# A change to a kernel

A Trainium2 kernel in Tile for eight cores. Each change is traced through the code before it is run; then its result is given, and at the end why.

## The inputs

From the reference program:

~~~python
D_MODEL = 1024
BATCH = 1
SEQ = 256
DEPTH = 1
MLA_HEADS = 8
MLA_Q_LORA = 384
MLA_KV_LORA = 256
MLA_DN = 64
MLA_DR = 32
MLA_DV = 64
ROPE_THETA = 10000.0
Q_BLOCK = 128
SSM_HEADS = 16
SSM_HEAD_DIM = 64
SSM_D_INNER = SSM_HEADS * SSM_HEAD_DIM
SSM_GROUPS = 4
SSM_STATE = 64
SSM_CONV = 5
SSM_CHUNK = 128
SSM_CONV_DIM = SSM_D_INNER + 2 * SSM_GROUPS * SSM_STATE
CNV_CH = 512
CNV_WIDTH = 31
N_EXPERTS = 32
TOP_K = 4
D_FF = 1024
SWIGLU_LIMIT = 7.0
SWIGLU_ALPHA = 1.702
MOE_BLOCK = 128
DN_ALPHA = (2 * DEPTH) ** 0.25
DN_BETA = (8 * DEPTH) ** -0.25
IN_SIZES = (MLA_Q_LORA, MLA_KV_LORA, MLA_DR,
            SSM_D_INNER, SSM_CONV_DIM, 2 * SSM_HEADS,
            CNV_CH, CNV_CH,
            3 * D_MODEL)
N_IN = sum(IN_SIZES)
kernel_name = "hybrid_mla_ssd_conformer_moe_deepnorm"
~~~

The reference program's inputs, by name, type and shape, before any split over the cores:

~~~text
x: bfloat16 [1, 256, 1024]
w_in: bfloat16 [1, 1024, 7360]
b_in: bfloat16 [1, 7360]
mla_q_norm: bfloat16 [1, 384]
mla_kv_norm: bfloat16 [1, 256]
mla_w_uq: bfloat16 [1, 384, 768]
mla_w_ukv: bfloat16 [1, 256, 1024]
w_br_attn: bfloat16 [1, 512, 1024]
ssm_conv_w: bfloat16 [1, 5, 1536]
ssm_conv_b: bfloat16 [1, 1536]
ssm_dt_bias: bfloat16 [1, 2, 16]
ssm_a_log: bfloat16 [1, 2, 16]
ssm_d: bfloat16 [1, 16]
ssm_norm: bfloat16 [1, 1024]
w_br_ssm: bfloat16 [1, 1024, 1024]
cnv_dw_w: bfloat16 [1, 31, 512]
cnv_dw_b: bfloat16 [1, 512]
cnv_ln_g: bfloat16 [1, 512]
cnv_ln_b: bfloat16 [1, 512]
w_br_conv: bfloat16 [1, 512, 1024]
b_br_conv: bfloat16 [1, 1024]
w_out: bfloat16 [1, 1024, 1024]
ln1_g: bfloat16 [1, 1024]
ln1_b: bfloat16 [1, 1024]
router_w: bfloat16 [1, 1024, 32]
router_b: bfloat16 [1, 32]
moe_w_gate_up: bfloat16 [1, 32, 1024, 2048]
moe_b_gate_up: bfloat16 [1, 32, 2048]
moe_w_down: bfloat16 [1, 32, 1024, 1024]
moe_b_down: bfloat16 [1, 32, 1024]
ln2_g: bfloat16 [1, 1024]
ln2_b: bfloat16 [1, 1024]
~~~

## The kernel

This version passes the check below. Parts that the changes do not touch are left out, as marked.

~~~python
import ml_dtypes
import numpy as np
import concourse.bass as bass
from concourse import mybir
BF = mybir.dt.bfloat16
F32 = mybir.dt.float32
H = mybir.dt.float16
I32 = mybir.dt.int32
ALU = mybir.AluOpType
ACT = mybir.ActivationFunctionType
AX = mybir.AxisListType
EIGHT = ("core_a", "core_b", "hbm")
GROUPS = [list(range(8))]
ALPHA = 2.0 ** 0.25
C = 96
def input_shard_spec():
    s = EIGHT
    return {
        "mla_q_norm": (None, s), "mla_kv_norm": (None, s),
        "mla_w_uq": (None, None, s), "mla_w_ukv": (None, None, s),
        "w_br_attn": (None, None, s), "w_br_ssm": (None, None, s), "w_br_conv": (None, None, s),
        "ssm_dt_bias": (None, None, s), "ssm_a_log": (None, None, s), "ssm_d": (None, s), "ssm_norm": (None, s),
        "cnv_dw_w": (None, None, s), "cnv_dw_b": (None, s), "cnv_ln_g": (None, s), "cnv_ln_b": (None, s),
        "b_br_conv": (None, s), "w_out": (None, None, s),
        "moe_w_gate_up": (None, s, None, None), "moe_b_gate_up": (None, s, None),
        "moe_w_down": (None, s, None, None), "moe_b_down": (None, s, None),
    }
# ... lines 28 to 38 left out
    pos = (np.arange(256)[:, None] * 10000.0 ** (-np.arange(0, 32, 2) / 32.0)[None, :]).astype(np.float32)
# ... lines 40 to 47 left out
def kernel(tc, ins, outs):
    nc = tc.nc
    v, sc, gp, pe, sy = nc.vector, nc.scalar, nc.gpsimd, nc.tensor, nc.sync
# ... lines 51 to 54 left out
    pid_v = v.partition_id()
    win = ins["w_in"][0].rearrange("(k p) n -> p k n", p=128)
    b_in = ins["b_in"]
    def mm(out, l, r, first, last):
        return pe.matmul(out, lhsT=l, rhs=r, start=first, stop=last)
    def gather(out, src):
        with tc.collective(replica_groups=GROUPS, shared_outs=[out[:]], sems=1) as cc:
            (r,) = cc.sems
            inc = cc.remote_dma_broadcast_einops(out[:], src[:], remote_sem=r, repeat="R p f -> S p R f")
            cc.wait_inc(r, inc, acquire=[out[:]])
    def payload(pool, n, name, tag=""):
        snd = pool.tile([128, n], I32, name=name + "s")
        rcv = pool.tile([128, 8, n], I32, name=name + "r", tag=tag or name + "r")
        return snd, rcv
    wp = tc.alloc_tile_pool(name="wp", bufs=2)
    cp = tc.alloc_tile_pool(name="cp", bufs=1)
    pp = tc.alloc_tile_pool(name="pp", bufs=8, space=bass.MemoryType.PSUM)
    psum = [pp]
    def ps(shape, dt=F32, name="ps", tag="ps"):
        return psum[-1].tile(shape, dt, name=name, tag=tag)
    def warm(n, l, r):
        o = ps([128, 512], name="warm")
        for _ in range(n):
            mm(o[:], l, r, True, True)
    wgu, wdn = {}, {}
    def expert_tiles(e, pool):
        wgu[e] = pool.tile([128, 8, 2048], BF, name=f"wgu{e}", tag="wgu")
        wdn[e] = pool.tile([128, 8, 1024], BF, name=f"wdn{e}", tag="wdn")
    stream = []
    def paced(dst, src):
        d = sy.dma_start(out=dst, in_=src)
        shape = dst.shape
        size, run = 2, 2 * shape[-1]
        for n in shape:
            size *= n
        cost = size / (330e3 if run >= 512 else 180e3)
        k, tot = len(stream) - 1, 0.0
        while k >= 0 and tot < 2.4:
            tot += stream[k][1]
            k -= 1
        if k >= 0:
            tc.add_manual_dep(d.ins, stream[k][0].ins.name,
                              mybir.DependencyInfo(mybir.DependencyClass.Sync, mybir.DependencyReason.DATA),
                              reason="load stream depth")
        stream.append((d, cost))
    def load_gu(e):
        src = ins["moe_w_gate_up"][0, e].rearrange("(k p) n -> p k n", p=128)
        for k in range(8):
            for n in range(2):
                paced(wgu[e][:, k, n * 1024:n * 1024 + 1024], src[:, k, n * 1024:n * 1024 + 1024])
                if later:
                    row(*later.pop(0), sy)
    def load_dn(e):
        src = ins["moe_w_down"][0, e].rearrange("(k p) n -> p k n", p=128)
        for k in range(8):
            paced(wdn[e][:, k, :], src[:, k, :])
    cb = cp.tile([128, 896], BF, name="cb")
    cf = cp.tile([128, 128], F32, name="cf")
    ident = cp.tile([128, 128], F32, name="ident")
    identb, triu, tril, triu_s = (cb[:, 128 * q:128 * q + 128] for q in range(4))
    iota = cb[:, 512:512 + C]
    negu, negl = cb[:, 640:768], cb[:, 768:896]
    onesb = cp.tile([128, 128], BF, name="onesb")
    half = cp.tile([128, 16], F32, name="half")
    lnb = cp.tile([128, 2, 128], F32, name="lnb")
    vrd = cp.tile([32, 128], BF, name="vrd")
    x1own = cp.tile([128, 2, 128], F32, name="x1own")
    g4w = cp.tile([128, 8, 204], I32, name="g4w")
    g4 = g4w[:].bitcast(BF)
    cst = cp.tile([128, 2, 32], F32, name="cst")
    gbc = cp.tile([128, 16], F32, name="gbc")
    bgc = cp.tile([128, 64], F32, name="bgc")
    bgr = cp.tile([64, 128], BF, name="bgr")
    bdn = cp.tile([4, 1024], BF, name="bdn")
    identh = cp.tile([128, 128], H, name="identh")
    pb = tc.alloc_tile_pool(name="pb", bufs=1, side="right")
    p1 = tc.alloc_tile_pool(name="p1", bufs=1)
    def T(shape, dt, name, tag=""):
        return p1.tile(shape, dt, name=name, tag=tag or name)
    def B(shape, dt, name, tag=""):
        return pb.tile(shape, dt, name=name, tag=tag or name)
    sc.preload_act_table_set("natural_log_exp_and_others")
    xsb = T([128, 2, 1024], BF, "xsb", tag="tga")
    xv = ins["x"][0].rearrange("(t p) d -> p t d", p=128)
    sy.dma_start(out=xsb[:, 0, :], in_=xv[:, 0, :])
    sc.dma_start(out=cb[:, 0:128], in_=cb_d[:, 0:128])
    sc.dma_start(out=xsb[:, 1, :], in_=xv[:, 1, :])
    wc = T([128, 8, 96], BF, "wc")
    paced(wc[:, :, 0:48], win[:, :, bass.ds(pid * 48, 48)])
    paced(wc[:, :, 64:96], win[:, :, bass.ds(pid * 32 + 384, 32)])
    vra = T([128, 128], BF, "vra")
    vrb = T([128, 128], BF, "vrb")
    vrc = B([128, 128], BF, "vrc")
    for q in (vra[:], vrb[:], vrc[:]):
        gp.memset(q, 0.0)
    grp_g = pid_g // 2
    grp = pid // 2
    def row(dst, src, eng=None):
        (eng or gp).dma_start(out=dst, in_=src)
    row(vra[0:1, 0:48], b_in[0:1, bass.ds(pid * 48, 48)], sy)
    row(vra[0:1, 64:96], b_in[0:1, bass.ds(pid * 32 + 384, 32)], sy)
    row(vra[1:2, 0:48], ins["mla_q_norm"][0:1, :])
    row(vra[1:2, 64:96], ins["mla_kv_norm"][0:1, :])
# ... lines 158 to 162 left out
    sc.dma_start(out=cb[:, 128:896], in_=cb_d[:, 128:896])
    wdk = T([128, 8, 64], BF, "wdk")
    paced(wdk[:, :, 0:32], win[:, :, 640:672])
    paced(wdk[:, :, 32:64], win[:, :, 3232:3264])
    wag = T([128, 8, 2, 64], BF, "wag")
    paced(wag[:, :, 1, :], win[:, :, bass.ds(pid * 64 + 3776, 64)])
# ... lines 169 to 186 left out
    wbc = T([128, 8, 128], BF, "wbc", tag="d")
    paced(wbc[:, :, 0:64], win[:, :, bass.ds(grp * 64 + 2720, 64)])
    paced(wbc[:, :, 64:128], win[:, :, bass.ds(grp * 64 + 2976, 64)])
    row(vrb[9:10, :], ins["ssm_norm"][0:1, :], sy)
    row(vrb[10:11, 64:128], ins["cnv_ln_g"][0:1, :], sy)
    row(vrb[11:12, 64:128], ins["cnv_ln_b"][0:1, :], sy)
    row(cf[:], cf_d[:], sy)
    wqk = T([128, 8, 224], BF, "wqk")
    v.memset(wqk[:], 0.0)
    paced(wqk[0:48, :, 0:96], ins["mla_w_uq"][0].rearrange("(r p) f -> p r f", p=48))
    paced(wqk[64:96, :, 96:224], ins["mla_w_ukv"][0].rearrange("(r p) f -> p r f", p=32))
    wz = T([128, 8, 128], BF, "wz", tag="e")
    paced(wz[:], win[:, :, bass.ds(pid * 128 + 672, 128)])
    row(vrc[0:3, :], b_in[0:1, 4288:7360].rearrange("o (r c) -> (o r) c", c=1024)[:, bass.ds(pid * 128, 128)], sy)
    row(vrc[3:4, :], ins["b_br_conv"][0:1, :], sy)
    wg = B([128, 8, 3, 128], BF, "wg", tag="f")
    for j in range(3):
        paced(wg[:, :, j, :], win[:, :, bass.ds(pid * 128 + 4288 + 1024 * j, 128)])
    wb = B([128, 8, 128], BF, "wb")
    paced(wb[0:64], ins["w_br_attn"][0].rearrange("(r p) f -> p r f", p=64))
    paced(wb[64:128], ins["w_br_conv"][0].rearrange("(r p) f -> p r f", p=64))
    wbs = B([128, 8, 128], BF, "wbs")
    paced(wbs[:], ins["w_br_ssm"][0].rearrange("(r p) f -> p r f", p=128))
    wo = B([128, 8, 128], BF, "wo")
    paced(wo[:], ins["w_out"][0].rearrange("(r p) f -> p r f", p=128))
    xown = B([128, 2, 128], BF, "xown")
    paced(xown[:], xv[:, :, bass.ds(pid * 128, 128)])
    rwv = ins["router_w"][0].rearrange("(r p) e -> p r e", p=128)
    rwb = B([128, 8, 32], BF, "rwb")
    paced(rwb[:], rwv)
    rwo = B([128, 32], BF, "rwo")
    paced(rwo[:], ins["router_w"][0][bass.ds(pid * 128, 128), :])
    later = [(vrc[4:5, :], ins["ln1_g"][0:1, bass.ds(pid * 128, 128)]),
             (vrc[5:6, :], ins["ln1_b"][0:1, bass.ds(pid * 128, 128)]),
             (vrc[8:9, 0:32], ins["router_b"][0:1, :]),
             (vrd[0:8, :], ins["ln1_g"][0].rearrange("(r p) -> r p", p=128)),
             (vrd[8:16, :], ins["ln1_b"][0].rearrange("(r p) -> r p", p=128)),
             (vrd[16:24, :], ins["ln2_g"][0].rearrange("(r p) -> r p", p=128)),
             (vrd[24:32, :], ins["ln2_b"][0].rearrange("(r p) -> r p", p=128)),
             (bgr[:], ins["moe_b_gate_up"][0].rearrange("e (c p) -> (e c) p", p=128)),
             (bdn[:], ins["moe_b_down"][0])]
    for e in range(2):
        expert_tiles(e, wp)
        load_gu(e)
        load_dn(e)
    def bcast(out, vr_, r, c0, n, first, last):
        return mm(out, identb[:, r:r + 1].to_broadcast([128, 128]), vr_[:, c0:c0 + n], first, last)
    def bcast_k(out, vr_, r):
        return mm(out, identb[0:32, r:r + 1].to_broadcast([32, 128]), vr_[:, :], True, True)
    def colbias(out, vr_, r, c0, m, n, first, last):
        return mm(out, vr_[:, c0:c0 + m], identb[:, r:r + 1].to_broadcast([128, n]), first, last)
    v.memset(onesb[:], 1.0)
    v.memset(half[:], -0.5)
    v.memset(wc[:, :, 48:64], 0.0)
    v.tensor_copy(out=identh[:], in_=identb)
    ii = T([128, 64], BF, "ii")
    v.tensor_copy(out=ii[0:64, :], in_=identb[0:64, 0:64])
    v.tensor_copy(out=ii[64:128, :], in_=identb[64:128, 64:128])
    order1 = tc.manual_schedule(engines={mybir.EngineType.PE})
    order1.__enter__()
    xT = T([128, 8, 256], BF, "xT")
    for h in range(2):
        px = ps([128, 4, 256], BF)
        for k in range(4):
            for t in range(2):
                kk = 4 * h + k
                pe.transpose(out=px[:, k, t * 128:(t + 1) * 128], in_=xsb[:, t, kk * 128:(kk + 1) * 128], identity=identb)
        if h == 0:
            v.tensor_copy(out=xT[:, 0:4, :], in_=px[:])
        else:
            sc.copy(out=xT[:, 4:8, :], in_=px[:])
    def proj(w, m=128, last=True):
        o = ps([128, 256])
        for k in range(8):
            mm(o[0:m, :], w(k), xT[:, k, :], k == 0, last and k == 7)
        return o
    pay0w, cew = payload(p1, 132, "pay0")
    pay0, ce = pay0w[:].bitcast(H), cew[:].bitcast(H)
    gp.memset(pay0w[96:128, 0:128], 0)
    csq = T([96, 256], BF, "csq")
    pc = proj(lambda k: wc[:, k, :], 96)
    pva = ps([128, 128], BF)
    pe.transpose(out=pva[:], in_=vra[:], identity=identb)
    va = T([128, 2], F32, "va")
    v.tensor_copy(out=va[:], in_=pva[:, 0:2])
    sc.activation(out=csq[:], in_=pc[0:96, :], func=ACT.Square, bias=va[0:96, 0:1])
    v.tensor_scalar(out=pay0[0:96, 0:256], in0=pc[0:96, :], scalar1=va[0:96, 0:1], scalar2=va[0:96, 1:2],
                    op0=ALU.add, op1=ALU.mult)
# ... lines 275 to 291 left out
    sc.activation(out=nA[:], in_=dtb[:, 4:8], func=ACT.Exp)
# ... lines 293 to 301 left out
    sc.activation(out=dneg[:], in_=dneg[:], func=ACT.Exp)
    sc.activation(out=dneg[:], in_=dneg[:], func=ACT.Ln, bias=1.0)
# ... lines 304 to 309 left out
    sc.activation(out=ldt[:], in_=dt[:], func=ACT.Ln)
    abc = T([128, 2, 4, 128], H, "abc")
    gp.tensor_copy(out=abc[:].rearrange("p a b c -> p (a b) c"),
                   in_=av[:].rearrange("p a b -> p (a b)").unsqueeze(2).to_broadcast([128, 8, 128]))
    def rstd(dst, src, mul, eps):
        n = dst.shape[1]
        v.tensor_scalar(out=dst, in0=src, scalar1=mul, scalar2=eps, op0=ALU.mult, op1=ALU.add)
        gp.tensor_tensor(out=dst, in0=dst, in1=half[:, 0:n], op=ALU.pow)
# ... lines 318 to 335 left out
    gp.tensor_scalar(out=vrh[:], in0=vrb[:], scalar1=0.5, scalar2=None, op0=ALU.mult)
    def pre_conv(w, brow, name):
        o = proj(w)
        u = T([128, 260], H, name)
        gp.memset(u[:, 0:2], 0.0)
        gp.memset(u[:, 258:260], 0.0)
        sc.activation(out=u[:, 2:258], in_=o[:], func=ACT.Identity, bias=vc[:, brow:brow + 1])
        return u
    uxs = pre_conv(lambda k: wxs[:, k, :], 1, "uxs")
    ubc = pre_conv(lambda k: wbc[:, k, :], 2, "ubc")
    th = p1.tile([128, 256], F32, name="th", tag="slt", bufs=2)
    sc.activation(out=th[:], in_=pg[:], func=ACT.Tanh, bias=vh[:, 4:5], scale=0.5)
# ... lines 348 to 352 left out
    gp.tensor_tensor(out=dg[:, 0:10, :], in0=identb.unsqueeze(1).to_broadcast([128, 10, 128]),
                     in1=vh[:, 13:23].unsqueeze(2).to_broadcast([128, 10, 128]), op=ALU.mult)
# ... lines 355 to 366 left out
    E = T([128, 2, 2, 384], F32, "E", tag="tga")
# ... lines 368 to 381 left out
        gp.tensor_tensor(out=dsl, in0=dsl, in1=E[:, :, st_, 256:384], op=ALU.add)
# ... lines 383 to 400 left out
    sinb = cf[:, 64:128].rearrange("p (t c) -> p t c", t=2)
    def rope(dst, src, name):
        ra = T([128, 2, 32], F32, "ra" + name)
        rb = T([128, 2, 32], F32, "rb" + name)
        v.tensor_tensor(out=ra[:], in0=src, in1=cosb, op=ALU.mult)
        v.tensor_tensor(out=rb[:, :, 0:16], in0=src[:, :, 16:32], in1=sinb[:, :, 0:16], op=ALU.mult)
        v.tensor_tensor(out=rb[:, :, 16:32], in0=src[:, :, 0:16], in1=sinb[:, :, 16:32], op=ALU.mult)
        v.tensor_tensor(out=dst, in0=ra[:], in1=rb[:], op=ALU.add)
# ... lines 409 to 416 left out
    gp.tensor_tensor(out=rrf, in0=rrf, in1=half[:, 0:4], op=ALU.pow)
# ... lines 418 to 423 left out
    sc.copy(out=qk[:, 0:2, 0:64], in_=pq[:, :, 0:64])
# ... lines 425 to 433 left out
    sc.activation(out=tbc[:], in_=pbc[:], func=ACT.Tanh)
# ... lines 435 to 440 left out
    txs = p1.tile([128, 256], F32, name="txs", tag="slt", bufs=2)
    sc.activation(out=txs[:], in_=pxs[:], func=ACT.Tanh)
# ... lines 443 to 461 left out
        sc.activation(out=pr[:, t, :], in_=psc[t][:], func=ACT.Exp, bias=nmx[:, tt], scale=rq[:, tt], accum_out=sm[:, tt])
# ... lines 463 to 465 left out
    M = T([128, 2, 2, 256], BF, "M", tag="c")
# ... lines 467 to 472 left out
    sc.copy(out=xst[:], in_=pxt[:])
    gt = B([128, 2, 3, 128], F32, "gt")
    def gates(t):
        pgt = ps([128, 384])
        for k in range(8):
            mm(pgt[:], xT[:, k, t * 128:(t + 1) * 128], wg[:, k, :, :].rearrange("p a b -> p (a b)"), k == 0, False)
        for j in range(3):
            bcast(pgt[:, 128 * j:128 * j + 128], vrc, j, 0, 128, False, j == 2)
        sc.activation(out=gt[:, t, :, :].rearrange("p a b -> p (a b)"), in_=pgt[:], func=ACT.Tanh, scale=0.5)
# ... lines 482 to 484 left out
        v.reciprocal(out=sm[:, tt], in_=sm[:, tt])
# ... lines 486 to 490 left out
    sc.copy(out=pT[:, 1, :], in_=ppt[:, 1, :])
# ... lines 492 to 494 left out
    tz = p1.tile([128, 256], F32, name="tz", tag="slt", bufs=2)
    sc.activation(out=tz[:], in_=pz[:], func=ACT.Tanh, scale=0.5)
# ... lines 497 to 507 left out
    sc.activation(out=ysq[:], in_=y1[:], func=ACT.Square)
# ... lines 509 to 516 left out
    sc.copy(out=pay1h[0:64, :], in_=pO[:])
# ... lines 518 to 529 left out
    ct = p1.tile([128, 256], F32, name="ct", tag="slt", bufs=2)
    ch = T([128, 256], F32, "ch")
    putv = put[hi].rearrange("p a b -> p (a b)")
    sc.activation(out=ct[hi], in_=putv, func=ACT.Tanh, scale=vh[hi, 10:11], bias=vh[hi, 11:12])
# ... lines 534 to 538 left out
    w3 = tc.alloc_tile_pool(name="w3", bufs=1, reuse_waits="tile")
# ... lines 540 to 577 left out
        sc.activation(out=ms1[:, g, :], in_=pS[1][:, g, :], func=ACT.Copy, scale=rs[:, 2 * g + 1:2 * g + 2])
# ... lines 579 to 581 left out
    gp.tensor_tensor(out=ms1[:, 0:2, :], in0=ms1[:, 0:2, :], in1=ms1[:, 2:4, :], op=ALU.add)
    gp.tensor_tensor(out=mS[:, 1, :], in0=ms1[:, 0, :], in1=ms1[:, 1, :], op=ALU.add)
# ... lines 584 to 599 left out
    sc.copy(out=lnb[:].rearrange("p a b -> p (a b)"), in_=plb[:, 0:256])
# ... lines 601 to 615 left out
    for q in range(2):
        for r in range(8):
            mm(pcs[:, q, :], gbb[:, 8 * q + r:8 * q + r + 1].to_broadcast([128, 128]), rwb[:, r, :], r == 0, q == 0 and r == 7)
    bcast(pcs[:, 1, :], vrc, 8, 0, 32, False, True)
    v.tensor_copy(out=cst[:], in_=pcs[:])
    pm = ps([128, 2, 128], name="pm")
    for t in range(2):
        for r in range(8):
            mm(pm[:, t, :], g2[:, r, t * 128:(t + 1) * 128], wo[:, r, :], r == 0, r == 7)
    rx = x1own
    v.scalar_tensor_tensor(out=rx[:], in0=xown[:], scalar=ALPHA, in1=pm[:], op0=ALU.mult, op1=ALU.add)
    pay4w = pb.tile([128, 204], I32, name="pay4w")
    pxo = ps([128, 256])
    for t in range(2):
        pe.transpose(out=pxo[:, t * 128:(t + 1) * 128], in_=rx[:, t, :], identity=ident[:])
    rT = B([128, 256], F32, "rT")
    sc.copy(out=rT[:], in_=pxo[:])
    gp.tensor_copy(out=pay4w[:, 0:128].bitcast(BF), in_=rx[:].rearrange("p a b -> p (a b)"))
    for t in range(2):
        v.bn_stats(out=pay4w[:, 192 + 6 * t:198 + 6 * t].bitcast(F32), in_=rx[:, t, :])
# ... lines 636 to 639 left out
    gather(g4w, pay4w)
    warm(8, g4[:, 0, 0:128], g4[:, 1:3, 0:256])
    order2.__exit__(None, None, None)
    order3 = tc.manual_schedule(engines={mybir.EngineType.PE, mybir.EngineType.DVE, mybir.EngineType.Activation})
    order3.__enter__()
    pb.release()
    expert_tiles(3, wp)
    load_gu(3)
    load_dn(3)
    p2 = tc.alloc_tile_pool(name="p2", bufs=1, side="right", reuse_waits="tile")
    T = lambda shape, dt, name, tag="": p2.tile(shape, dt, name=name, tag=tag or name)
    def stats(got, tag):
        m = T([128, 2, 2], F32, "lnm" + tag)
        for t in range(2):
            v.bn_aggr(out=m[:, t, :], in_=got[:, :, 6 * t:6 * t + 6])
        s_ = T([128, 2], F32, "lns" + tag)
        rstd(s_[:], m[:, :, 1], 1.0, 1e-5)
        return m, s_
    def affine(r, dst, gi):
        v.tensor_tensor(out=r[:], in0=r[:], in1=lnb[:, gi, :].unsqueeze(1).to_broadcast([128, 2, 128]), op=ALU.mult)
        v.tensor_tensor(out=dst[:], in0=r[:], in1=lnb[:, gi + 1, :].unsqueeze(1).to_broadcast([128, 2, 128]), op=ALU.add)
    mu, s1 = stats(g4w[:, :, 192:204].bitcast(F32), "1")
    nmu = T([128, 2, 2], F32, "nmu")
    v.tensor_scalar(out=nmu[:, 0, :], in0=mu[:, :, 0], scalar1=-1.0, scalar2=None, op0=ALU.mult)
    lg = T([128, 2, 32], F32, "lg")
    v.tensor_reduce(out=lg[:].rearrange("p a b -> p (a b)"), in_=g4w[:, :, 128:192].bitcast(F32).rearrange("p r c -> p c r"),
                    axis=AX.X, op=ALU.add)
    for t in range(2):
        v.scalar_tensor_tensor(out=lg[:, t, :], in0=cst[:, 0, :], scalar=nmu[:, 0, t:t + 1], in1=lg[:, t, :], op0=ALU.mult, op1=ALU.add)
        v.scalar_tensor_tensor(out=lg[:, t, :], in0=lg[:, t, :], scalar=s1[:, t:t + 1], in1=cst[:, 1, :], op0=ALU.mult, op1=ALU.add)
    v.tensor_tensor(out=nmu[:, 1, :], in0=nmu[:, 0, :], in1=s1[:], op=ALU.mult)
    x1n = T([128, 8, 2, 128], H, "x1n", tag="big0")
    for t in range(2):
        sc.activation(out=x1n[:, :, t, :], in_=g4[:, :, t * 128:(t + 1) * 128], func=ACT.Identity, scale=s1[:, t:t + 1], bias=nmu[:, 1, t:t + 1])
    m8 = T([128, 2, 8], F32, "m8")
    own = T([128, 2, 4], F32, "own")
    maskb = T([128, 2, 4], BF, "maskb")
    for t in range(2):
        v.max(out=m8[:, t, :], in_=lg[:, t, :])
    v.tensor_copy(out=own[:], in_=lg[:, :, bass.ds(pid_v * 4, 4)])
    v.tensor_tensor(out=maskb[:], in0=own[:], in1=m8[:, :, 3:4].to_broadcast([128, 2, 4]), op=ALU.is_ge)
    ppos = ps([128, 2, 4])
    mm(ppos[:, 0, :], triu_s, maskb[:, 0, :], True, True)
    mm(ppos[:, 1, :], onesb[:], maskb[:, 0, :], True, False)
    mm(ppos[:, 1, :], triu_s, maskb[:, 1, :], False, True)
    warm(3, g4[:, 0, 0:128], g4[:, 1:3, 0:256])
    pos = T([128, 2, 4], F32, "pos")
    v.scalar_tensor_tensor(out=pos[:], in0=ppos[:], scalar=1.0, in1=maskb[:], op0=ALU.add, op1=ALU.mult)
    hb = tc.alloc_tile_pool(name="hb", bufs=2, side="right")
    def gather_tokens(es, r):
        n = len(es)
        S = hb.tile([128, 2, n, C], H, name=f"S{n}", tag="S", bufs=1)
        xg = hb.tile([128, 8, n, C], H, name="xg", bufs=1) if r == 0 else T([128, 8, n, C], H, "xg1", tag="g5")
        for t in range(2):
            for i, e in enumerate(es):
                if r == 0:
                    v.tensor_scalar(out=S[:, t, i], in0=iota, scalar1=pos[:, t, e:e + 1], scalar2=None, op0=ALU.is_equal)
                else:
                    v.tensor_scalar(out=S[:, t, i], in0=iota, scalar1=float(r * C), scalar2=pos[:, t, e:e + 1], op0=ALU.add, op1=ALU.is_equal)
        for k in range(8):
            o = ps([128, n, C], name="oxg")
            for t in range(2):
                mm(o[:].rearrange("p a b -> p (a b)"), x1n[:, k, t, :], S[:, t].rearrange("p a b -> p (a b)"), t == 0, t == 1)
            if k % 2 == 0:
                v.tensor_scalar(out=xg[:, k], in0=o[:], scalar1=gbc[:, k:k + 1], scalar2=gbc[:, 8 + k:9 + k], op0=ALU.mult, op1=ALU.add)
            else:
                sc.activation(out=xg[:, k], in_=o[:], func=ACT.Identity, scale=gbc[:, k:k + 1], bias=gbc[:, 8 + k:9 + k])
        return S, [xg[:, :, i, :] for i in range(n)]
    def scatter_back(es, S):
        n = len(es)
        GT = []
        for i, e in enumerate(es):
            SG = hb.tile([128, 2, C], H, name="SG")
            for t in range(2):
                v.tensor_scalar(out=SG[:, t], in0=S[:, t, i], scalar1=G[:, t, e:e + 1], scalar2=None, op0=ALU.mult)
            g_ = hb.tile([C, 256], H, name=f"GT{n}", bufs=n)
            og = ps([C, 256], H, name="og")
            for t in range(2):
                pe.transpose(out=og[:, t * 128:(t + 1) * 128], in_=SG[:, t], identity=identh[:])
            v.tensor_copy(out=g_[:], in_=og[:])
            GT.append(g_)
        return GT
    def up(e, q, xg, wgu_, h_):
        pgu = [ps([128, 4, C], name="pgu") for _ in range(2)]
        for i in range(2):
            for j in range(4):
                c0 = 1024 * i + 128 * (4 * q + j)
                for k in range(8):
                    mm(pgu[i][:, j, :], wgu_[:, k, c0:c0 + 128], xg[:, k, :], k == 0, k == 7)
        g_ = hb.tile([128, 4, C], BF, name="g_")
        u_ = hb.tile([128, 4, C], BF, name="u_")
        t_ = hb.tile([128, 4, C], BF, name="t_")
        for j in range(4):
            c = 16 * e + 4 * q + j
            v.tensor_scalar(out=g_[:, j, :], in0=pgu[0][:, j, :], scalar1=bgc[:, c:c + 1], scalar2=7.0, op0=ALU.add, op1=ALU.min)
        sc.activation(out=t_[:], in_=g_[:], func=ACT.Tanh, scale=0.851)
        for j in range(4):
            c = 16 * e + 4 * q + j
            sc.activation(out=u_[:, j, :], in_=pgu[1][:, j, :], func=ACT.Identity, bias=bgc[:, c + 8:c + 9])
        v.tensor_scalar(out=u_[:], in0=u_[:], scalar1=7.0, scalar2=-7.0, op0=ALU.min, op1=ALU.max)
        v.scalar_tensor_tensor(out=u_[:], in0=u_[:], scalar=1.0, in1=g_[:], op0=ALU.add, op1=ALU.mult)
        v.scalar_tensor_tensor(out=h_[:, 4 * q:4 * q + 4, :], in0=t_[:], scalar=1.0, in1=u_[:], op0=ALU.add, op1=ALU.mult)
    def down(r, h_, wdn_):
        yb = hb.tile([C, 1024], BF, name="yb", tag=f"yb{r > 0}", bufs=1 if r else 3)
        py = [ps([C, 512], name="py") for _ in range(2)]
        for j in range(8):
            for n in range(2):
                mm(py[n][:], h_[:, j, :], wdn_[:, j, n * 512:(n + 1) * 512], j == 0, j == 7)
        v.tensor_copy(out=yb[:, 0:512], in_=py[0][:])
        sc.copy(out=yb[:, 512:1024], in_=py[1][:])
        return yb
    def hidden():
        return hb.tile([128, 8, C], BF, name="h_")
    S0, XG = gather_tokens(range(4), 0)
    nm0 = T([128, 2], F32, "nm0")
    se = T([128, 2], F32, "se")
    e4 = T([128, 2, 4], F32, "e4")
    G = T([128, 2, 4], F32, "G")
    Gb = T([128, 2, 4], BF, "Gb")
    v.tensor_scalar(out=nm0[:], in0=m8[:, :, 0], scalar1=-1.0, scalar2=None, op0=ALU.mult)
    for t in range(2):
        sc.activation(out=e4[:, t, :], in_=m8[:, t, 0:4], func=ACT.Exp, bias=nm0[:, t:t + 1], accum_out=se[:, t:t + 1])
        sc.activation(out=G[:, t, :], in_=own[:, t, :], func=ACT.Exp, bias=nm0[:, t:t + 1])
    pp.release()
    psum.append(tc.alloc_tile_pool(name="pp2", bufs=4, space=bass.MemoryType.PSUM, reuse_waits="tile"))
    hs = [hidden() for _ in range(2)]
    up(0, 0, XG[0], wgu[0], hs[0])
    up(0, 1, XG[0], wgu[0], hs[0])
    up(1, 0, XG[1], wgu[1], hs[1])
    ybs = [down(0, hs[0], wdn[0])]
    hs.append(hidden())
    v.reciprocal(out=se[:], in_=se[:])
    for t in range(2):
        v.scalar_tensor_tensor(out=G[:, t, :], in0=G[:, t, :], scalar=se[:, t:t + 1], in1=maskb[:, t, :], op0=ALU.mult, op1=ALU.mult)
    v.tensor_copy(out=Gb[:], in_=G[:])
    v.tensor_scalar(out=G[:], in0=G[:], scalar1=0.5, scalar2=None, op0=ALU.mult)
    up(1, 1, XG[1], wgu[1], hs[1])
    GTs0 = scatter_back(range(4), S0)
    up(2, 0, XG[2], wgu[2], hs[2])
    pct = ps([128, 4])
    for t in range(2):
        mm(pct[:], onesb[:], maskb[:, t, :], t == 0, t == 1)
    cmax = T([128, 1], F32, "cmax")
    v.tensor_reduce(out=cmax[:], in_=pct[:], axis=AX.X, op=ALU.max)
    cmi = T([128, 1], I32, "cmi")
    v.tensor_copy(out=cmi[:], in_=cmax[:])
    most = nc.values_load(cmi[0:1, 0:1], min_val=0, max_val=256)
    pg4 = ps([4, 256], BF)
    for t in range(2):
        pe.transpose(out=pg4[:, t * 128:(t + 1) * 128], in_=Gb[:, t, :], identity=identb)
    G4 = T([4, 256], BF, "G4")
    v.tensor_copy(out=G4[:], in_=pg4[:])
    ovf = T([128, 2, 1024], BF, "ovf", tag="big1")
    for t in range(2):
        for n in range(2):
            o = ps([128, 512], name="ob")
            mm(o[:], G4[:, t * 128:(t + 1) * 128], bdn[:, n * 512:(n + 1) * 512], True, True)
            if n == 0:
                v.tensor_copy(out=ovf[:, t, n * 512:(n + 1) * 512], in_=o[:])
            else:
                sc.copy(out=ovf[:, t, n * 512:(n + 1) * 512], in_=o[:])
    ybs.append(down(0, hs[1], wdn[1]))
    hs.append(hidden())
    for t in range(2):
        v.tensor_scalar(out=x1own[:, t, :], in0=x1own[:, t, :], scalar1=mu[:, t, 0:1], scalar2=s1[:, t:t + 1], op0=ALU.subtract, op1=ALU.mult)
    affine(x1own, x1own, 0)
    up(2, 1, XG[2], wgu[2], hs[2])
    gb2 = T([128, 2, 1024], H, "gb2")
    for q in range(2):
        for n in range(2):
            o = ps([128, 512], name="ogb")
            for r in range(4):
                bcast_k(o[:, 128 * r:128 * r + 128], vrd, 16 + 8 * q + 4 * n + r)
            v.tensor_copy(out=gb2[:, q, 512 * n:512 * n + 512], in_=o[:])
    with tc.If(most > C):
        expert_tiles(4, wp)
        for e in range(4):
            for k in range(8):
                sy.dma_start(out=wgu[4][:, k, :], in_=ins["moe_w_gate_up"][0, e, k * 128:(k + 1) * 128, :])
                sy.dma_start(out=wdn[4][:, k, :], in_=ins["moe_w_down"][0, e, k * 128:(k + 1) * 128, :])
            for r in range(1, -(-256 // C)):
                S1, (xg,) = gather_tokens([e], r)
                (GT,) = scatter_back([e], S1)
                h4 = hb.tile([128, 8, C], BF, name="h4", bufs=1)
                for q in range(2):
                    up(e, q, xg, wgu[4], h4)
                yb = down(r, h4, wdn[4])
                for t in range(2):
                    for n in range(2):
                        o = ps([128, 512], name="oo")
                        mm(o[:], GT[:, t * 128:(t + 1) * 128], yb[:, n * 512:(n + 1) * 512], True, True)
                        sl = ovf[:, t, n * 512:(n + 1) * 512]
                        v.tensor_tensor(out=sl, in0=sl, in1=o[:], op=ALU.add)
    oc = [[ps([128, 512], name="oc", tag="oc") for n in range(2)] for t in range(2)]
    def combine(e, first, last):
        for t in range(2):
            for n in range(2):
                if e < 0:
                    mm(oc[t][n][:], identb, ovf[:, t, n * 512:(n + 1) * 512], first, last)
                else:
                    mm(oc[t][n][:], GTs0[e][:, t * 128:(t + 1) * 128], ybs[e][:, n * 512:(n + 1) * 512], first, last)
    ybs.append(down(0, hs[2], wdn[2]))
    combine(-1, True, False)
    combine(0, False, False)
    for q in range(2):
        up(3, q, XG[3], wgu[3], hs[3])
    combine(1, False, False)
    combine(2, False, False)
    ybs.append(down(0, hs[3], wdn[3]))
    combine(3, False, True)
    pay5 = T([128, 8, 2, 128], BF, "pay5", tag="big0")
    for t in range(2):
        for n in range(2):
            dst = pay5[:, 4 * n:4 * n + 4, t, :]
            ov = oc[t][n][:].rearrange("p (a b) -> p a b", a=4)
            if n == 0:
                v.tensor_copy(out=dst, in_=ov)
            else:
                sc.copy(out=dst, in_=ov)
    warm(12, identb, gb2[:, 0, 0:512])
    order3.__exit__(None, None, None)
    g5 = T([128, 8, 256], BF, "g5")
    with tc.collective(replica_groups=GROUPS, shared_outs=[g5[:]], sems=1) as cc:
        (r_,) = cc.sems
        inc = cc.remote_dma_broadcast_einops(g5[:], pay5[:].rearrange("p a b c -> p a (b c)"), remote_sem=r_, rearrange="R P S F -> S P R F")
        cc.wait_inc(r_, inc, acquire=[g5[:]])
    pr5 = ps([128, 256], name="pr5")
    for r in range(8):
        mm(pr5[:], identb, g5[:, r, :], r == 0, r == 7)
    r2 = T([128, 2, 128], F32, "r2")
    v.scalar_tensor_tensor(out=r2[:], in0=x1own[:], scalar=ALPHA, in1=pr5[:].rearrange("p (a b) -> p a b", a=2), op0=ALU.mult, op1=ALU.add)
    payn = T([128, 2, 6], F32, "payn")
    payr = T([128, 2, 128], H, "payr")
    for t in range(2):
        v.bn_stats(out=payn[:, t, :], in_=r2[:, t, :])
    sc.copy(out=payr[:], in_=r2[:])
    gn = T([128, 8, 12], F32, "gn")
    of = T([128, 8, 2, 128], H, "of", tag="big1")
    with tc.collective(replica_groups=GROUPS, shared_outs=[gn[:], of[:]], sems=2) as cc:
        r1_, r2_ = cc.sems
        i1 = cc.remote_dma_broadcast_einops(gn[:], payn[:].rearrange("p a b -> p (a b)"), remote_sem=r1_, repeat="R p f -> S p R f")
# ... lines 881 to 892 left out
    sc.activation(out=zv[1], in_=of[:, :, 1, :], func=ACT.Identity, scale=s2[:, 1:2], bias=nm2[:, 1:2])
# ... lines 894 to 896 left out
        sy.dma_start(out=ov[t], in_=outb[:, t, :])
# ... lines 898 to 900 left out
~~~

## The check

Each version is built for the chip and then run in the instruction-level simulator with its race detector on. The run must end, and the outputs must be finite and agree with the reference within bounds. A version can fail by a data race, a semaphore race, a deadlock, NaN or inf, wrong values, a read of memory that it has not written, or a refusal by the build. The simulator fills memory that was never written with NaN and refuses most reads of bytes that still belong to an earlier tile. Tile gives a tile its slot at its first write; tiles of one tag take their slots in the order in which the code first writes them, while other ready work may be reordered; a deadlock over slots is found when the kernel is built.

## Change 1, to the kernel above

~~~diff
--- before.py
+++ after.py
@@ -117,7 +117,7 @@
     onesb = cp.tile([128, 128], BF, name="onesb")
     half = cp.tile([128, 16], F32, name="half")
     lnb = cp.tile([128, 2, 128], F32, name="lnb")
-    vrd = cp.tile([32, 128], BF, name="vrd")
+    vrd = cp.tile([16, 128], BF, name="vrd")
     x1own = cp.tile([128, 2, 128], F32, name="x1own")
     g4w = cp.tile([128, 8, 204], I32, name="g4w")
     g4 = g4w[:].bitcast(BF)
@@ -125,7 +125,7 @@
     gbc = cp.tile([128, 16], F32, name="gbc")
     bgc = cp.tile([128, 64], F32, name="bgc")
     bgr = cp.tile([64, 128], BF, name="bgr")
-    bdn = cp.tile([4, 1024], BF, name="bdn")
+    yb0 = cp.tile([C + 4, 1024], BF, name="yb0")
     identh = cp.tile([128, 128], H, name="identh")
     pb = tc.alloc_tile_pool(name="pb", bufs=1, side="right")
     p1 = tc.alloc_tile_pool(name="p1", bufs=1)
@@ -221,18 +221,14 @@
              (vrc[8:9, 0:32], ins["router_b"][0:1, :]),
              (vrd[0:8, :], ins["ln1_g"][0].rearrange("(r p) -> r p", p=128)),
              (vrd[8:16, :], ins["ln1_b"][0].rearrange("(r p) -> r p", p=128)),
-             (vrd[16:24, :], ins["ln2_g"][0].rearrange("(r p) -> r p", p=128)),
-             (vrd[24:32, :], ins["ln2_b"][0].rearrange("(r p) -> r p", p=128)),
              (bgr[:], ins["moe_b_gate_up"][0].rearrange("e (c p) -> (e c) p", p=128)),
-             (bdn[:], ins["moe_b_down"][0])]
+             (yb0[C:C + 4, :], ins["moe_b_down"][0])]
     for e in range(2):
         expert_tiles(e, wp)
         load_gu(e)
         load_dn(e)
     def bcast(out, vr_, r, c0, n, first, last):
         return mm(out, identb[:, r:r + 1].to_broadcast([128, 128]), vr_[:, c0:c0 + n], first, last)
-    def bcast_k(out, vr_, r):
-        return mm(out, identb[0:32, r:r + 1].to_broadcast([32, 128]), vr_[:, :], True, True)
     def colbias(out, vr_, r, c0, m, n, first, last):
         return mm(out, vr_[:, c0:c0 + m], identb[:, r:r + 1].to_broadcast([128, n]), first, last)
     v.memset(onesb[:], 1.0)
@@ -648,6 +644,9 @@
     load_dn(3)
     p2 = tc.alloc_tile_pool(name="p2", bufs=1, side="right", reuse_waits="tile")
     T = lambda shape, dt, name, tag="": p2.tile(shape, dt, name=name, tag=tag or name)
+    gb2 = T([128, 2, 1024], BF, "gb2")
+    for q, name in enumerate(("ln2_g", "ln2_b")):
+        paced(gb2[:, q, :], ins[name][0:1, :].to_broadcast([128, 1024]))
     def stats(got, tag):
         m = T([128, 2, 2], F32, "lnm" + tag)
         for t in range(2):
@@ -655,9 +654,6 @@
         s_ = T([128, 2], F32, "lns" + tag)
         rstd(s_[:], m[:, :, 1], 1.0, 1e-5)
         return m, s_
-    def affine(r, dst, gi):
-        v.tensor_tensor(out=r[:], in0=r[:], in1=lnb[:, gi, :].unsqueeze(1).to_broadcast([128, 2, 128]), op=ALU.mult)
-        v.tensor_tensor(out=dst[:], in0=r[:], in1=lnb[:, gi + 1, :].unsqueeze(1).to_broadcast([128, 2, 128]), op=ALU.add)
     mu, s1 = stats(g4w[:, :, 192:204].bitcast(F32), "1")
     nmu = T([128, 2, 2], F32, "nmu")
     v.tensor_scalar(out=nmu[:, 0, :], in0=mu[:, :, 0], scalar1=-1.0, scalar2=None, op0=ALU.mult)
@@ -666,36 +662,42 @@
                     axis=AX.X, op=ALU.add)
     for t in range(2):
         v.scalar_tensor_tensor(out=lg[:, t, :], in0=cst[:, 0, :], scalar=nmu[:, 0, t:t + 1], in1=lg[:, t, :], op0=ALU.mult, op1=ALU.add)
+    v.tensor_tensor(out=nmu[:, 1, :], in0=nmu[:, 0, :], in1=s1[:], op=ALU.mult)
+    for t in range(2):
         v.scalar_tensor_tensor(out=lg[:, t, :], in0=lg[:, t, :], scalar=s1[:, t:t + 1], in1=cst[:, 1, :], op0=ALU.mult, op1=ALU.add)
-    v.tensor_tensor(out=nmu[:, 1, :], in0=nmu[:, 0, :], in1=s1[:], op=ALU.mult)
     x1n = T([128, 8, 2, 128], H, "x1n", tag="big0")
-    for t in range(2):
-        sc.activation(out=x1n[:, :, t, :], in_=g4[:, :, t * 128:(t + 1) * 128], func=ACT.Identity, scale=s1[:, t:t + 1], bias=nmu[:, 1, t:t + 1])
+    sc.activation(out=x1n[:, :, 0, :], in_=g4[:, :, 0:128], func=ACT.Identity, scale=s1[:, 0:1], bias=nmu[:, 1, 0:1])
+    gp.tensor_scalar(out=x1n[:, :, 1, :], in0=g4[:, :, 128:256], scalar1=s1[:, 1:2], scalar2=nmu[:, 1, 1:2], op0=ALU.mult, op1=ALU.add)
     m8 = T([128, 2, 8], F32, "m8")
-    own = T([128, 2, 4], F32, "own")
     maskb = T([128, 2, 4], BF, "maskb")
+    own = lg[:, :, bass.ds(pid_v * 4, 4)]
     for t in range(2):
         v.max(out=m8[:, t, :], in_=lg[:, t, :])
-    v.tensor_copy(out=own[:], in_=lg[:, :, bass.ds(pid_v * 4, 4)])
-    v.tensor_tensor(out=maskb[:], in0=own[:], in1=m8[:, :, 3:4].to_broadcast([128, 2, 4]), op=ALU.is_ge)
+    v.tensor_tensor(out=maskb[:], in0=own, in1=m8[:, :, 3:4].to_broadcast([128, 2, 4]), op=ALU.is_ge)
     ppos = ps([128, 2, 4])
     mm(ppos[:, 0, :], triu_s, maskb[:, 0, :], True, True)
     mm(ppos[:, 1, :], onesb[:], maskb[:, 0, :], True, False)
     mm(ppos[:, 1, :], triu_s, maskb[:, 1, :], False, True)
+    pct = ps([128, 4])
+    for t in range(2):
+        mm(pct[:], onesb[:], maskb[:, t, :], t == 0, t == 1)
     warm(3, g4[:, 0, 0:128], g4[:, 1:3, 0:256])
     pos = T([128, 2, 4], F32, "pos")
     v.scalar_tensor_tensor(out=pos[:], in0=ppos[:], scalar=1.0, in1=maskb[:], op0=ALU.add, op1=ALU.mult)
     hb = tc.alloc_tile_pool(name="hb", bufs=2, side="right")
-    def gather_tokens(es, r):
-        n = len(es)
-        S = hb.tile([128, 2, n, C], H, name=f"S{n}", tag="S", bufs=1)
-        xg = hb.tile([128, 8, n, C], H, name="xg", bufs=1) if r == 0 else T([128, 8, n, C], H, "xg1", tag="g5")
+    def one_hot(es, r):
+        n, e = len(es), es[0]
+        S = hb.tile([128, 2, n, C], H, name=f"S{n}", tag=f"S{n}", bufs=2 if n > 1 else 1)
         for t in range(2):
-            for i, e in enumerate(es):
-                if r == 0:
-                    v.tensor_scalar(out=S[:, t, i], in0=iota, scalar1=pos[:, t, e:e + 1], scalar2=None, op0=ALU.is_equal)
-                else:
-                    v.tensor_scalar(out=S[:, t, i], in0=iota, scalar1=float(r * C), scalar2=pos[:, t, e:e + 1], op0=ALU.add, op1=ALU.is_equal)
+            if r == 0:
+                v.tensor_tensor(out=S[:, t], in0=iota.unsqueeze(1).to_broadcast([128, n, C]),
+                                in1=pos[:, t, e:e + n].unsqueeze(2).to_broadcast([128, n, C]), op=ALU.is_equal)
+            else:
+                v.tensor_scalar(out=S[:, t, 0], in0=iota, scalar1=float(r * C), scalar2=pos[:, t, e:e + 1], op0=ALU.add, op1=ALU.is_equal)
+        return S
+    def gather_tokens(S, r):
+        n = S.shape[2]
+        xg = hb.tile([128, 8, n, C], H, name="xg", bufs=2) if r == 0 else T([128, 8, n, C], H, "xg1", tag="g5")
         for k in range(8):
             o = ps([128, n, C], name="oxg")
             for t in range(2):
@@ -704,21 +706,23 @@
                 v.tensor_scalar(out=xg[:, k], in0=o[:], scalar1=gbc[:, k:k + 1], scalar2=gbc[:, 8 + k:9 + k], op0=ALU.mult, op1=ALU.add)
             else:
                 sc.activation(out=xg[:, k], in_=o[:], func=ACT.Identity, scale=gbc[:, k:k + 1], bias=gbc[:, 8 + k:9 + k])
-        return S, [xg[:, :, i, :] for i in range(n)]
-    def scatter_back(es, S):
-        n = len(es)
-        GT = []
-        for i, e in enumerate(es):
-            SG = hb.tile([128, 2, C], H, name="SG")
-            for t in range(2):
-                v.tensor_scalar(out=SG[:, t], in0=S[:, t, i], scalar1=G[:, t, e:e + 1], scalar2=None, op0=ALU.mult)
-            g_ = hb.tile([C, 256], H, name=f"GT{n}", bufs=n)
-            og = ps([C, 256], H, name="og")
-            for t in range(2):
-                pe.transpose(out=og[:, t * 128:(t + 1) * 128], in_=SG[:, t], identity=identh[:])
-            v.tensor_copy(out=g_[:], in_=og[:])
-            GT.append(g_)
-        return GT
+        return [xg[:, :, i, :] for i in range(n)]
+    def gated(e, S, i, bias=False):
+        n = C + 4 if bias else C
+        SG = hb.tile([128, 2, n], H, name=f"SG{n}", bufs=1 if bias else 3)
+        for t in range(2):
+            gp.tensor_scalar(out=SG[:, t, 0:C], in0=S[:, t, i], scalar1=Gh[:, t, e:e + 1], scalar2=None, op0=ALU.mult)
+        if bias:
+            gp.tensor_copy(out=SG[:, :, C:n], in_=G[:])
+        return SG
+    def turned(SG, r):
+        n = SG.shape[2]
+        g_ = hb.tile([n, 256], H, name=f"GT{n}{r > 0}", bufs=1 if r or n > C else 3)
+        og = ps([n, 256], H, name="og")
+        for t in range(2):
+            pe.transpose(out=og[:, t * 128:(t + 1) * 128], in_=SG[:, t], identity=identh[:])
+        sc.copy(out=g_[:], in_=og[:])
+        return g_
     def up(e, q, xg, wgu_, h_):
         pgu = [ps([128, 4, C], name="pgu") for _ in range(2)]
         for i in range(2):
@@ -739,97 +743,88 @@
         v.tensor_scalar(out=u_[:], in0=u_[:], scalar1=7.0, scalar2=-7.0, op0=ALU.min, op1=ALU.max)
         v.scalar_tensor_tensor(out=u_[:], in0=u_[:], scalar=1.0, in1=g_[:], op0=ALU.add, op1=ALU.mult)
         v.scalar_tensor_tensor(out=h_[:, 4 * q:4 * q + 4, :], in0=t_[:], scalar=1.0, in1=u_[:], op0=ALU.add, op1=ALU.mult)
-    def down(r, h_, wdn_):
-        yb = hb.tile([C, 1024], BF, name="yb", tag=f"yb{r > 0}", bufs=1 if r else 3)
+    def down(yb, h_, wdn_):
         py = [ps([C, 512], name="py") for _ in range(2)]
         for j in range(8):
             for n in range(2):
                 mm(py[n][:], h_[:, j, :], wdn_[:, j, n * 512:(n + 1) * 512], j == 0, j == 7)
-        v.tensor_copy(out=yb[:, 0:512], in_=py[0][:])
-        sc.copy(out=yb[:, 512:1024], in_=py[1][:])
+        v.tensor_copy(out=yb[0:C, 0:512], in_=py[0][:])
+        sc.copy(out=yb[0:C, 512:1024], in_=py[1][:])
         return yb
     def hidden():
         return hb.tile([128, 8, C], BF, name="h_")
-    S0, XG = gather_tokens(range(4), 0)
+    S01 = one_hot((0, 1), 0)
+    S23 = one_hot((2, 3), 0)
+    XG = gather_tokens(S01, 0)
     nm0 = T([128, 2], F32, "nm0")
     se = T([128, 2], F32, "se")
     e4 = T([128, 2, 4], F32, "e4")
+    ow = T([128, 2, 4], F32, "ow")
     G = T([128, 2, 4], F32, "G")
-    Gb = T([128, 2, 4], BF, "Gb")
-    v.tensor_scalar(out=nm0[:], in0=m8[:, :, 0], scalar1=-1.0, scalar2=None, op0=ALU.mult)
+    Gh = T([128, 2, 4], F32, "Gh")
+    ovf = T([128, 2, 1024], BF, "ovf", tag="big1")
+    gp.tensor_scalar(out=nm0[:], in0=m8[:, :, 0], scalar1=-1.0, scalar2=None, op0=ALU.mult)
+    gp.memset(ovf[:], 0.0)
+    v.tensor_copy(out=ow[:], in_=own)
     for t in range(2):
         sc.activation(out=e4[:, t, :], in_=m8[:, t, 0:4], func=ACT.Exp, bias=nm0[:, t:t + 1], accum_out=se[:, t:t + 1])
-        sc.activation(out=G[:, t, :], in_=own[:, t, :], func=ACT.Exp, bias=nm0[:, t:t + 1])
+        sc.activation(out=G[:, t, :], in_=ow[:, t, :], func=ACT.Exp, bias=nm0[:, t:t + 1])
+    cnt = T([128, 5], F32, "cnt")
+    v.tensor_copy(out=cnt[:, 0:4], in_=pct[:])
+    v.tensor_reduce(out=cnt[:, 4:5], in_=cnt[:, 0:4], axis=AX.X, op=ALU.max)
+    cmi = T([128, 5], I32, "cmi")
+    v.tensor_copy(out=cmi[:], in_=cnt[:])
     pp.release()
     psum.append(tc.alloc_tile_pool(name="pp2", bufs=4, space=bass.MemoryType.PSUM, reuse_waits="tile"))
     hs = [hidden() for _ in range(2)]
     up(0, 0, XG[0], wgu[0], hs[0])
+    XG += gather_tokens(S23, 0)
+    v.reciprocal(out=se[:], in_=se[:])
+    for t in range(2):
+        v.scalar_tensor_tensor(out=G[:, t, :], in0=G[:, t, :], scalar=se[:, t:t + 1], in1=maskb[:, t, :], op0=ALU.mult, op1=ALU.mult)
+    v.tensor_scalar(out=Gh[:], in0=G[:], scalar1=0.5, scalar2=None, op0=ALU.mult)
+    SGs = [gated(e, S01 if e < 2 else S23, e % 2, e == 0) for e in range(4)]
+    for t in range(2):
+        gp.tensor_scalar(out=x1own[:, t, :], in0=x1own[:, t, :], scalar1=mu[:, t, 0:1], scalar2=s1[:, t:t + 1], op0=ALU.subtract, op1=ALU.mult)
+    gp.tensor_tensor(out=x1own[:], in0=x1own[:], in1=lnb[:, 0, :].unsqueeze(1).to_broadcast([128, 2, 128]), op=ALU.mult)
+    gp.tensor_tensor(out=x1own[:], in0=x1own[:], in1=lnb[:, 1, :].unsqueeze(1).to_broadcast([128, 2, 128]), op=ALU.add)
     up(0, 1, XG[0], wgu[0], hs[0])
     up(1, 0, XG[1], wgu[1], hs[1])
-    ybs = [down(0, hs[0], wdn[0])]
+    ybs = [down(yb0, hs[0], wdn[0])]
     hs.append(hidden())
-    v.reciprocal(out=se[:], in_=se[:])
-    for t in range(2):
-        v.scalar_tensor_tensor(out=G[:, t, :], in0=G[:, t, :], scalar=se[:, t:t + 1], in1=maskb[:, t, :], op0=ALU.mult, op1=ALU.mult)
-    v.tensor_copy(out=Gb[:], in_=G[:])
-    v.tensor_scalar(out=G[:], in0=G[:], scalar1=0.5, scalar2=None, op0=ALU.mult)
     up(1, 1, XG[1], wgu[1], hs[1])
-    GTs0 = scatter_back(range(4), S0)
+    GTs = [turned(SGs[e], 0) for e in range(4)]
     up(2, 0, XG[2], wgu[2], hs[2])
-    pct = ps([128, 4])
-    for t in range(2):
-        mm(pct[:], onesb[:], maskb[:, t, :], t == 0, t == 1)
-    cmax = T([128, 1], F32, "cmax")
-    v.tensor_reduce(out=cmax[:], in_=pct[:], axis=AX.X, op=ALU.max)
-    cmi = T([128, 1], I32, "cmi")
-    v.tensor_copy(out=cmi[:], in_=cmax[:])
-    most = nc.values_load(cmi[0:1, 0:1], min_val=0, max_val=256)
-    pg4 = ps([4, 256], BF)
-    for t in range(2):
-        pe.transpose(out=pg4[:, t * 128:(t + 1) * 128], in_=Gb[:, t, :], identity=identb)
-    G4 = T([4, 256], BF, "G4")
-    v.tensor_copy(out=G4[:], in_=pg4[:])
-    ovf = T([128, 2, 1024], BF, "ovf", tag="big1")
-    for t in range(2):
-        for n in range(2):
-            o = ps([128, 512], name="ob")
-            mm(o[:], G4[:, t * 128:(t + 1) * 128], bdn[:, n * 512:(n + 1) * 512], True, True)
-            if n == 0:
-                v.tensor_copy(out=ovf[:, t, n * 512:(n + 1) * 512], in_=o[:])
-            else:
-                sc.copy(out=ovf[:, t, n * 512:(n + 1) * 512], in_=o[:])
-    ybs.append(down(0, hs[1], wdn[1]))
+    most = nc.values_load(cmi[0:1, 4:5], min_val=0, max_val=256)
+    def yb_tile(r=0):
+        return hb.tile([C, 1024], BF, name="yb", tag=f"yb{r > 0}", bufs=1 if r else 3)
+    ybs.append(down(yb_tile(), hs[1], wdn[1]))
     hs.append(hidden())
-    for t in range(2):
-        v.tensor_scalar(out=x1own[:, t, :], in0=x1own[:, t, :], scalar1=mu[:, t, 0:1], scalar2=s1[:, t:t + 1], op0=ALU.subtract, op1=ALU.mult)
-    affine(x1own, x1own, 0)
     up(2, 1, XG[2], wgu[2], hs[2])
-    gb2 = T([128, 2, 1024], H, "gb2")
-    for q in range(2):
-        for n in range(2):
-            o = ps([128, 512], name="ogb")
-            for r in range(4):
-                bcast_k(o[:, 128 * r:128 * r + 128], vrd, 16 + 8 * q + 4 * n + r)
-            v.tensor_copy(out=gb2[:, q, 512 * n:512 * n + 512], in_=o[:])
     with tc.If(most > C):
-        expert_tiles(4, wp)
-        for e in range(4):
-            for k in range(8):
-                sy.dma_start(out=wgu[4][:, k, :], in_=ins["moe_w_gate_up"][0, e, k * 128:(k + 1) * 128, :])
-                sy.dma_start(out=wdn[4][:, k, :], in_=ins["moe_w_down"][0, e, k * 128:(k + 1) * 128, :])
-            for r in range(1, -(-256 // C)):
-                S1, (xg,) = gather_tokens([e], r)
-                (GT,) = scatter_back([e], S1)
-                h4 = hb.tile([128, 8, C], BF, name="h4", bufs=1)
-                for q in range(2):
-                    up(e, q, xg, wgu[4], h4)
-                yb = down(r, h4, wdn[4])
-                for t in range(2):
-                    for n in range(2):
-                        o = ps([128, 512], name="oo")
-                        mm(o[:], GT[:, t * 128:(t + 1) * 128], yb[:, n * 512:(n + 1) * 512], True, True)
-                        sl = ovf[:, t, n * 512:(n + 1) * 512]
-                        v.tensor_tensor(out=sl, in0=sl, in1=o[:], op=ALU.add)
+        def overflow(e, r):
+            S1 = one_hot([e], r)
+            (xg,) = gather_tokens(S1, r)
+            GT = turned(gated(e, S1, 0), r)
+            h4 = hb.tile([128, 8, C], BF, name="h4", bufs=1)
+            for q in range(2):
+                up(e, q, xg, wgu[e or 1], h4)
+            yb = down(yb_tile(r), h4, wdn[e or 1])
+            for t in range(2):
+                for n in range(2):
+                    o = ps([128, 512], name="oo")
+                    mm(o[:], GT[:, t * 128:(t + 1) * 128], yb[:, n * 512:(n + 1) * 512], True, True)
+                    sl = ovf[:, t, n * 512:(n + 1) * 512]
+                    v.tensor_tensor(out=sl, in0=sl, in1=o[:], op=ALU.add)
+        for e in (1, 2, 3, 0):
+            more = nc.values_load(cmi[0:1, e:e + 1], min_val=0, max_val=256)
+            with tc.If(more > C):
+                if e == 0:
+                    for k in range(8):
+                        sy.dma_start(out=wgu[1][:, k, :], in_=ins["moe_w_gate_up"][0, e, k * 128:(k + 1) * 128, :])
+                        sy.dma_start(out=wdn[1][:, k, :], in_=ins["moe_w_down"][0, e, k * 128:(k + 1) * 128, :])
+                for r in range(1, -(-256 // C)):
+                    overflow(e, r)
     oc = [[ps([128, 512], name="oc", tag="oc") for n in range(2)] for t in range(2)]
     def combine(e, first, last):
         for t in range(2):
@@ -837,15 +832,15 @@
                 if e < 0:
                     mm(oc[t][n][:], identb, ovf[:, t, n * 512:(n + 1) * 512], first, last)
                 else:
-                    mm(oc[t][n][:], GTs0[e][:, t * 128:(t + 1) * 128], ybs[e][:, n * 512:(n + 1) * 512], first, last)
-    ybs.append(down(0, hs[2], wdn[2]))
+                    mm(oc[t][n][:], GTs[e][:, t * 128:(t + 1) * 128], ybs[e][:, n * 512:(n + 1) * 512], first, last)
     combine(-1, True, False)
     combine(0, False, False)
+    combine(1, False, False)
+    ybs.append(down(yb_tile(), hs[2], wdn[2]))
     for q in range(2):
         up(3, q, XG[3], wgu[3], hs[3])
-    combine(1, False, False)
     combine(2, False, False)
-    ybs.append(down(0, hs[3], wdn[3]))
+    ybs.append(down(yb_tile(), hs[3], wdn[3]))
     combine(3, False, True)
     pay5 = T([128, 8, 2, 128], BF, "pay5", tag="big0")
     for t in range(2):
~~~

### Trace

1. Hunks in the diff's order:
   - `vrd` becomes 16 rows. `bdn` becomes rows 96 to 99 of `yb0` `[100, 1024]` in `cp`.
   - `later` loses the two ln2 rows and `bcast_k` goes.
   - `gb2` becomes BF, is made first in `p2`, and is filled by two `paced` broadcast loads.
   - `affine` goes, the `nmu[:, 1]` line moves up, and `x1n` is split over ACT and GpSimd.
   - `own` becomes a view of `lg`, and `pct` moves into `pp`.
   - `gather_tokens` splits into `one_hot` (tags `S2`, `S1`) and a gather with `xg` at two buffers. `scatter_back` splits into `gated` (`SG100`, `SG96`) and `turned` (`GT100False`, `GT96False`, `GT96True`).
   - `down` takes `yb`. `ow`, `Gh`, `cnt` and a zeroed `ovf` appear, and the `x1own` normalisation moves to GpSimd.
   - The overflow branch gets a nested `If` per expert and uses `wgu[e or 1]`.
   - `combine` takes `GTs` in a new order.

2. Who fills `vrd` and `gb2`? `vrd[0:8]` and `vrd[8:16]` still get ln1, so all 16 rows are written. The reader that makes `gbc` is left out, so its slice is not shown. `gb2[:, q, :]` is loaded for q = 0 and 1 from `ins[name][0:1, :]`. The source step is zero, which the Trainium skill allows for a DMA source, and each destination element is named once. The old code loaded the same tensor into BF `vrd` on a plain queue, so no cast arises.

3. Can those loads jam the `sy` queue? They follow `load_dn(3)`, and expert 3 waits for an expert's slot in `wp`, that is, for the expert 0 work. The expert 0 work needs `x1n`, `S01`, `XG` and `wgu[0]`, none of which comes after `gb2` on `sy`. The first printed reader of `gb2` is `warm(12, identb, gb2[:, 0, 0:512])` at the end. No cycle here.

4. Do the bias rows land? `(yb0[C:C + 4, :], ins["moe_b_down"][0])` writes partitions 96 to 99, and `down` writes `yb[0:C, 0:512]` and `yb[0:C, 512:1024]`, partitions 0 to 95. `later` holds 7 entries and 16 `paced` calls of `load_gu(0)` pop them all. `SG100` columns 0 to 95 come from `S01 * Gh` and 96 to 99 from `G`. After `turned`, `GT` rows 96 to 99 are the ungated-by-half weights for the four experts. `combine(0)` contracts 100 rows on both sides, starting at partition 0. The sum is half-gated expert 0 plus G times bias, as the old `G4` and `bdn` product was. `gp.memset(ovf[:], 0.0)` covers the old initial value. Values agree.

5. New GpSimd work: is every operand in SBUF? `g4`, `s1`, `nmu`, `m8`, `S`, `Gh`, `G`, `x1own`, `mu` and `lnb` are all SBUF tiles. `pct` in PSUM is read by `v.tensor_copy`, and `og` by `sc.copy`. No GpSimd instruction touches PSUM. The two `x1n` writers take disjoint t halves, and the matmuls wait for both tiles' writers through the tracked accesses.

6. `nmu[:, 1, :]` still follows `s1` and `nmu[:, 0, :]`, and each `lg` chain keeps its order per t. `own` is read from `lg` after the last `lg` write, and `ow` copies it before the `G` exponentials. `nm0` is written on GpSimd before ACT reads it. These are tracked dependences.

7. Slots of tag `ps` in `pp`, eight banks: `ppos`, `pct`, `warm`, then `oxg` k = 0 to 7. Could `pct` hang the gather? Its reader `v.tensor_copy(out=cnt[:, 0:4], in_=pct[:])` comes on DVE after all even-k evacuations, and DVE and PE are held to code order. `ppos`, `pct`, `warm` and k = 0 to 4 fill eight slots. k = 5 needs a slot, and `pos` has read `ppos`, so that one is free.
   For k = 6 a strict rotation would land on `pct`, whose reader is behind the evacuation of k = 6: a cycle. Slots, however, are allocated from a free pool. By k = 6, `warm` has no reader and is free, and k = 0 has been evacuated on DVE and k = 1 on ACT, neither of which needs `pct`. For k = 7 another is free. One held slot leaves seven circulating, so the gather proceeds. This rests on the free-pool rule.

8. After `pp.release()`, `pp2` has four `ps` and four `oc` banks. `up(0, 0)` takes two, then eight `oxg` tiles of `[128, 2, 96]` (768 bytes, one bank) turn over with alternate DVE and ACT evacuations. `up`, `down` and `turned` hold at most two at once. `oc` is first written after the `If`, by `combine(-1)`. The four groups sit in four banks, and no other `first` matmul touches those banks while they are open.

9. Does GpSimd order close a loop? `gated` needs `Gh`, which needs `G`, `se` and the exponentials, which need `nm0`. PE uses the `SG` tiles only after `up(1, 1)`. computes `G` after the `XG` evacuations for `S23`, which need `x1n`, `pos` and `gbc`, and no `Gh` or `SG` tile. The chain runs one way.

10. Tag turnover: `xg` two tiles in two slots; `S2` two in two; `SG100` one; `SG96` three, with overflow tiles taking slots whose transposes precede the `If`; `GT96False` three in three, alive until `combine`; `GT96True` one, freed by the four `oo` matmuls; `ybFalse` three for experts 1 to 3. `h_` has two slots: `hs[2]` is first written in `up(2, 0)` after `down` of `hs[0]`, and `hs[3]` after `down` of `hs[1]`.

11. Overflow weights: order 1, 2, 3, 0. Experts 1 to 3 use their own resident tiles. For e = 0 both `wgu[1]` and `wdn[1]` are reloaded, all eight k, after the last use by expert 1, and the tracked reads hold the DMAs back. For r = 1, 2, the `S1` one-hot compares `iota + 96r` with `pos`. `cmi[0:1, e:e + 1]` is that expert's count and column 4 the maximum, so the skipped experts have no row past 96. `gated(e, S1, 0)` adds no bias rows, so the bias is not doubled.

12. Space: `xg` is 2 × 3072 = 6144 bytes, as before; `S` grows by 384, `SG` by 800; `yb0` and `gb2` keep their per-partition size, and `G4`, `Gb` and `own` disappear. Growth is small.

13. The riskiest access is the early `pct` in `pp`, held across the gather; it is closed by allocation from a free pool with `warm` and evacuated `oxg` tiles available. The next is the merged `yb0`, closed by its disjoint partition ranges. The unseen `vrd` and `gb2` readers leave some doubt. The forecast is a pass.

Verdict before the run: it passes the check (chance of passing: 73 in 100).

### Result

The version passed the check.

## Why change 1 passed

A near version deadlocked:

~~~text
concourse.bass_interp.DeadlockException: Deadlock detected!
Tile wgu4_3193 (needed by I-3192, BassTileConditionalBlock from kernel.py::821) is waiting for a slot of tag 'wgu' of pool 'wp' (bufs=2); all of that tag's slots are held by wgu1_236, wgu3_940.
If the tiles on a line above must be live at the same time, raise bufs= for their tag or give some of them another tag.
Core 0 deadlocked waiting for tile slot wgu4_3193 (space=SB, bytes=4194304, tag=Some("wgu_wp_101")) in instruction I-3192
~~~

From that version to this one:

~~~diff
--- before.py
+++ after.py
@@ -809,6 +809,6 @@
             h4 = hb.tile([128, 8, C], BF, name="h4", bufs=1)
             for q in range(2):
-                up(e, q, xg, wgu[4 if e == 0 else e], h4)
-            yb = down(yb_tile(r), h4, wdn[4 if e == 0 else e])
+                up(e, q, xg, wgu[e or 1], h4)
+            yb = down(yb_tile(r), h4, wdn[e or 1])
             for t in range(2):
                 for n in range(2):
@@ -821,8 +821,7 @@
             with tc.If(more > C):
                 if e == 0:
-                    expert_tiles(4, wp)
                     for k in range(8):
-                        sy.dma_start(out=wgu[4][:, k, :], in_=ins["moe_w_gate_up"][0, e, k * 128:(k + 1) * 128, :])
-                        sy.dma_start(out=wdn[4][:, k, :], in_=ins["moe_w_down"][0, e, k * 128:(k + 1) * 128, :])
+                        sy.dma_start(out=wgu[1][:, k, :], in_=ins["moe_w_gate_up"][0, e, k * 128:(k + 1) * 128, :])
+                        sy.dma_start(out=wdn[1][:, k, :], in_=ins["moe_w_down"][0, e, k * 128:(k + 1) * 128, :])
                 for r in range(1, -(-256 // C)):
                     overflow(e, r)
~~~

The risk is the weight slots of the overflow branch. Pool `wp` has `bufs=2`, and the near version's message says that `wgu1_236` and `wgu3_940` hold both slots of tag `wgu` when the conditional block I-3192 needs `wgu4_3193`. There, experts 1 to 3 read `wgu[e]` inside the branch, while expert 0 called `expert_tiles(4, wp)` inside it. By the diff's line numbers, line 821 is the inner `with tc.If(more > C):`, here expert 0's, and Tile schedules everything inside an `If` as one unit. So the outer branch needed a slot from tiles that the same branch reads; `wgu[3]` is also read after it by `up(3, q, XG[3], wgu[3], hs[3])`. Raising no new tile ends the cycle: this version loads expert 0 into `wgu[1]` and `wdn[1]` and computes with `wgu[e or 1]` and `wdn[e or 1]`.

Overwriting resident weights is safe for values because of `for e in (1, 2, 3, 0):`. Expert 1's overflow rounds come before the reload, its ordinary `up` and `down` come before the `If`, and after the reload only expert 0's overflow rounds read `wgu[1]` or `wdn[1]`. Tile's access tracking keeps the loads behind those reads.

The old kernel could raise `wgu[4]` because every overflow expert used that tile, so nothing in or after the branch read `wgu[1]`.

Rule: a slot is freed only after all accessors of its tile (Tile's release rule), and for a tile used both before and inside an `If` only after that whole `If`; the message names the waiting tile and the two holders, and the code's reads inside and after the outer branch close the cycle. Nothing reached a chip from the near version.

The trace in hindsight. Step 11 decided it, though only for values: it checked the order 1, 2, 3, 0 and that expert 0 reloads both tiles after expert 1's last use. It did not say why no fourth weight tile may be raised, and step 13 ranked the early `pct` and the merged `yb0` above this. Step 7 answered its slot question by the free-pool rule; the pass fits that, and the bank counts hold (3 + 5 = 8).

Step 2 left the `gbc` reader open, and step 13 the `vrd` and `gb2` readers; the pass settles these for the simulator. Step 3's reading that expert 3 waits on expert 0's slot agrees with the held tiles in the message. Step 11's "resident tiles" for expert 2 rested on left-out lines.

To carry over. When a conditional branch begins to read weight tiles that are already resident, recount the slots of their tag with those reads included: a new tile of that tag raised in the same branch cannot take a slot from them. If a resident tile is reloaded instead, check that its last reader precedes the reload.
